# A change to a kernel

A Trainium2 kernel in Tile. Each change is traced through the code before it is run; then its result is given, and at the end why.

## The inputs

From the reference program:

~~~python
D_MODEL = 1024
BATCH = 1
SEQ = 512
DEPTH = 1
DEC_BATCH = 8
DEC_SEQ = 1
PAST_LEN = 4096
PAGE_SIZE = 128
RET_DK = 256
RET_HEADS = D_MODEL // 256
RET_DV = 2 * RET_DK
RET_QK = RET_HEADS * RET_DK
RET_V = RET_HEADS * RET_DV
RET_CHUNK = 128
ROPE_BASE = 10000.0
GM_GROUPS = 4
GM_WIDTH = D_MODEL
GM_CG = GM_WIDTH // GM_GROUPS
GM_CHUNK = 128
D_FF = ((8 * D_MODEL // 3 + 255) // 256) * 256
EPS = 1e-6
D_IN = 2 * RET_QK + 2 * RET_V + 2 * GM_WIDTH + 2 * D_MODEL
SPLIT_IDX = (
    RET_QK,
    2 * RET_QK,
    2 * RET_QK + RET_V,
    2 * RET_QK + 2 * RET_V,
    2 * RET_QK + 2 * RET_V + GM_WIDTH,
    2 * RET_QK + 2 * RET_V + 2 * GM_WIDTH,
    2 * RET_QK + 2 * RET_V + 2 * GM_WIDTH + D_MODEL,
)
kernel_name = "retention_gmlp_hybrid_step"
_drawn_inputs = setup_inputs
def setup_inputs(seed: int = 0) -> dict:
    key = jax.random.key(seed)
    ks = jax.random.split(key, 20)
    nrm = lambda k, shape, s: jax.random.normal(k, shape, jnp.float32) * s
    return {
        "x_prompt": nrm(ks[0], (BATCH, SEQ, D_MODEL), 1.0),
        "x_sample": nrm(ks[1], (DEC_BATCH, DEC_SEQ, D_MODEL), 1.0),
        "state_ret": nrm(ks[2], (DEPTH, DEC_BATCH, RET_HEADS, RET_DK, RET_DV), 0.5),
        "norm_mix_g": 1.0 + nrm(ks[3], (DEPTH, D_MODEL), 0.05),
        "w_in": nrm(ks[4], (DEPTH, D_MODEL, D_IN), D_MODEL ** -0.5),
        "w_ret_o": nrm(ks[5], (DEPTH, RET_V, D_MODEL), RET_V ** -0.5),
        "gm_ln_g": 1.0 + nrm(ks[6], (DEPTH, GM_WIDTH), 0.05),
        "gm_ln_b": nrm(ks[7], (DEPTH, GM_WIDTH), 0.02),
        "gm_ws": nrm(ks[8], (DEPTH, GM_GROUPS, GM_CHUNK, GM_CHUNK), GM_CHUNK ** -0.5),
        "gm_bs": 1.0 + nrm(ks[9], (DEPTH, GM_GROUPS, GM_CHUNK), 0.1),
        "w_gm_o": nrm(ks[10], (DEPTH, GM_WIDTH, D_MODEL), GM_WIDTH ** -0.5),
        "w_o": nrm(ks[11], (DEPTH, D_MODEL, D_MODEL), D_MODEL ** -0.5),
        "norm_ffn_g": 1.0 + nrm(ks[12], (DEPTH, D_MODEL), 0.05),
        "w_ffn_in": nrm(ks[13], (DEPTH, D_MODEL, 2 * D_FF), D_MODEL ** -0.5),
        "w_ffn_down": nrm(ks[14], (DEPTH, D_FF, D_MODEL), D_FF ** -0.5),
        "norm_final_g": 1.0 + nrm(ks[15], (D_MODEL,), 0.05),
    }
def setup_inputs(seed=0):
    import zlib
    import numpy as np
    out = dict(_drawn_inputs(seed))
    spreads = {}
    factors = {'gm_ln_b': 2.874}
    for name, (base, spread) in spreads.items():
        noise = np.random.default_rng([zlib.crc32(name.encode()), seed]).standard_normal(out[name].shape)
        drawn = base * np.exp(spread * noise) if base else spread * noise
        out[name] = __import__('jax').numpy.asarray(drawn.astype(out[name].dtype))
    for name, factor in factors.items():
        out[name] = (out[name] * factor).astype(out[name].dtype)
    return out
~~~

## The kernel

This version passes the check below. Parts that the changes do not touch are left out, as marked.

~~~python
from contextlib import ExitStack
import concourse.bass as bass
import concourse.tile as tile
from concourse import mybir
from concourse._compat import with_exitstack
F32 = mybir.dt.float32
F32R = mybir.dt.float32r
I32 = mybir.dt.int32
AF = mybir.ActivationFunctionType
ALU = mybir.AluOpType
P = 128
D = 1024
KT = D // P
NP = 512
NS = 8
T = NP + NS
HT = T // 2
H = 4
DK = 256
DV = 512
NC = 4
G = 4
FF = 2816
NF = FF // P
PAST = 4096
EPS = 1e-6
SQW = 72
def halves(ap):
    return ap.rearrange("p (a b) -> p a b", a=2)
@with_exitstack
def step_kernel(ctx: ExitStack, tc: tile.TileContext, io):
    nc = tc.nc
# ... lines 33 to 39 stand in the diff
    psa = ctx.enter_context(tc.tile_pool(name="psa", bufs=4, space=bass.MemoryType.PSUM))
    def ttile(name):
        return tmp.tile([P, T], F32, name=name, tag="tmp")
    def pair(name):
# ... lines 44 to 49 stand in the diff
        return psa.tile([P, 512], F32, name=name, tag="aux")
    def ev(ps):
        return ps[:, :, 0:HT]
    def split(hi, lo, src, hi_eng=None, lo_eng=None):
        if hi_eng is None:
            nc.scalar.copy(out=hi, in_=src)
# ... lines 56 to 73 stand in the diff
                )
    def small_rsqrt(v, n, parts=P):
        i0 = small.tile([P, 16], I32, name="rs_i0")[:parts, 0:n]
        y = small.tile([P, 16], I32, name="rs_y")[:parts, 0:n]
        t = small.tile([P, 16], F32, name="rs_t")[:parts, 0:n]
        nc.vector.tensor_scalar(out=i0, in0=v.bitcast(I32), scalar1=1, scalar2=None, op0=ALU.logical_shift_right)
        nc.vector.tensor_scalar(out=y, in0=i0, scalar1=-1.0, scalar2=float(0x5F3759DF), op0=ALU.mult, op1=ALU.add)
        y = y.bitcast(F32)
        for _ in range(3):
            nc.vector.scalar_tensor_tensor(out=t, in0=y, scalar=-0.5, in1=y, op0=ALU.mult, op1=ALU.mult)
# ... lines 84 to 96 stand in the diff
        nc.vector.scalar_tensor_tensor(out=t, in0=y, scalar=-0.5, in1=y, op0=ALU.mult, op1=ALU.mult)
        nc.vector.tensor_tensor(out=t, in0=t, in1=v, op=ALU.mult)
# ... lines 99 to 118 stand in the diff
    def scaled_split(pr, src, g):
        nc.scalar.activation(out=pr[:, 0, :], in_=src, func=AF.Copy, scale=g)
        nc.vector.scalar_tensor_tensor(
            out=pr[:, 1, :], in0=src, scalar=g, in1=pr[:, 0, :].bitcast(F32), op0=ALU.mult, op1=ALU.subtract
        )
    ones_r = const.tile([P, P], F32R, name="ones_r")
    nc.vector.memset(ones_r.bitcast(F32), 1.0)
    ones_f = const.tile([P, P], F32, name="ones_f")
    nc.vector.memset(ones_f, 1.0)
    gains = const.tile([P, 3, KT], F32, name="gains")
# ... lines 129 to 177 stand in the diff
            w = weights(io["w_ret_o"][h, m2], 8)
            for s in range(2):
                ps = acc_psum("ps_ro")
                for j in range(NC):
                    product(ps, w, 4 * s + j, gated[j], j == 0, j == NC - 1)
                if h == 0:
                    if s == 0:
                        br.append(wide(f"br{m2}"))
                    nc.scalar.copy(out=halves(br[m2][:, s, :]), in_=ev(ps))
                else:
                    dst = halves(br[m2][:, s, :])
# ... lines 189 to 269 stand in the diff
            for d in range(2):
                for a, b in ((kh, qh), (kh, ql), (kl, qh)):
                    nc.tensor.matmul(
                        ps[:, 0:n], a[:, d, s * P : (s + 1) * P], b[:, d, s * P : NP], start=i == 0, stop=i == 5
                    )
                    i += 1
# ... lines 276 to 383 stand in the diff
            nc.gpsimd.dma_start(out=t, in_=src.partition_broadcast(P))
            return t
        lng = bload("lng", [P, D], io["lng"])
        lnb = bload("lnb", [P, D], io["lnb"])
        bst = bload("bst", [P, G * P], io["bs"])
        ws00 = bload("ws00", [P, 2 * G], io["ws00"])
        wst = gp.tile([P, G, P], F32, name="wst")
        nc.gpsimd.dma_start(out=wst, in_=io["wsT"])
        nc.gpsimd.affine_select(
            out=wst, in_=wst, compare_op=ALU.is_ge, fill=0.0, base=0, pattern=[[0, G], [1, P]], channel_multiplier=-1
        )
        wsh = gp.tile([P, G, P], F32R, name="wsh")
        wsl = gp.tile([P, G, P], F32R, name="wsl")
        split(wsh, wsl, wst)
        gvt = [flat(wide(f"gvt{c}")) for c in range(NC)]
        gvs = gp.tile([NS, D], F32, name="gvs")
        for j in range(KT):
            pv = z_tile(56 + j, "ps_gv")
            t = ttile("gvf")
            nc.vector.tensor_tensor(out=halves(t), in0=ev(pv), in1=halves(rstd), op=ALU.mult)
            nc.scalar.activation(out=t, in_=t, func=AF.Gelu_apprx_tanh)
            ps = aux("ps_gvt")
            for c in range(NC):
                nc.tensor.transpose(out=ps[:, c * P : (c + 1) * P], in_=t[:, c * P : (c + 1) * P], identity=ident)
            ps2 = aux("ps_gvs")
            nc.tensor.matmul(ps2[0:NS, 0:P], t[:, NP:T], ident, start=True, stop=True)
            for c in range(NC):
# ... lines 411 to 417 stand in the diff
            mv = small.tile([P, 2], F32, name="mv", bufs=2)
            for i in range(2):
                nc.vector.bn_stats(out=st[:parts, i, :], in_=v[:, i * 512 : (i + 1) * 512])
            nc.vector.bn_aggr(out=mv[:parts], in_=st[:parts].rearrange("p a b -> p (a b)"))
            ve = small.tile([P, 1], F32, name="ve", bufs=2)
            nc.vector.tensor_scalar(out=ve[:parts], in0=mv[:parts, 1:2], scalar1=EPS, scalar2=None, op0=ALU.add)
            r = small_rsqrt(ve[:parts], 1, parts)
            nc.vector.tensor_scalar(
                out=v, in0=v, scalar1=mv[:parts, 0:1], scalar2=r, op0=ALU.subtract, op1=ALU.mult
# ... lines 427 to 436 stand in the diff
            for j2 in range(2):
                ps = aux("ps_mix")
                for jj in range(4):
                    j = 4 * j2 + jj
                    fs = slice(j * P, (j + 1) * P)
                    for n, (a, b) in enumerate(((hi, wsh), (hi, wsl), (lo, wsh))):
                        nc.tensor.matmul(
                            ps[:, jj * P : (jj + 1) * P], a[:, fs], b[:, j // 2, :], start=n == 0, stop=n == 2
                        )
                for i in range(2):
                    g = 2 * j2 + i
                    nc.vector.tensor_tensor(
                        out=mixed[g][:, :, c * P : (c + 1) * P],
                        in0=ps[:, i * 256 : (i + 1) * 256].rearrange("p (a t) -> p a t", a=2),
                        in1=bst[:, g * P : (g + 1) * P].unsqueeze(1).to_broadcast([P, 2, P]), op=ALU.add,
                    )
        ps = aux("ps_gst")
        for j in range(KT):
            nc.tensor.matmul(
                ps[:, j * NS : (j + 1) * NS], gvs[:, j * P : (j + 1) * P], ident[0:NS, 0:NS], start=True, stop=True
            )
        for j in range(KT):
            g = j // 2
            nc.vector.tensor_scalar(
                out=mixed[g][:, j % 2, NP:T], in0=ps[:, j * NS : (j + 1) * NS], scalar1=ws00[:, g : g + 1],
                scalar2=ws00[:, G + g : G + g + 1], op0=ALU.mult, op1=ALU.add,
            )
        gm = []
        for j in range(KT):
            pu = z_tile(48 + j, "ps_gu")
            u = ttile("gu")
            nc.vector.tensor_tensor(out=halves(u), in0=ev(pu), in1=halves(rstd), op=ALU.mult)
            nc.scalar.activation(out=u, in_=u, func=AF.Gelu_apprx_tanh)
            nc.gpsimd.tensor_tensor(out=u, in0=u, in1=mixed[j // 2][:, j % 2, :], op=ALU.mult)
            pr = pair(f"gm{j}")
            split(pr[:, 0, :], pr[:, 1, :], u)
            gm.append(pr)
# ... lines 474 to 487 stand in the diff
        ps = acc_psum("ps_gm")
        for kt in range(KT):
            product(ps, w, kt, gm[kt], kt == 0, kt == KT - 1)
        s = ttile("ms")
        nc.vector.tensor_tensor(out=halves(s), in0=ev(ps), in1=halves(sg[i // 2][:, i % 2, :]), op=ALU.mult)
        nc.gpsimd.tensor_tensor(out=s, in0=s, in1=br[i // 2][:, i % 2, :], op=ALU.add)
        pr = pair(f"m{i}")
        split(pr[:, 0, :], pr[:, 1, :], s)
        mm.append(pr)
    hs = []
    hg = []
    sq = const.tile([P, T], F32, name="sq")
    for i in range(KT):
        xt = ttile("xr")
        nc.sync.dma_start(out=xt, in_=io["xT"][i * P : (i + 1) * P, :])
        w = weights(io["w_o"][i], KT)
        ps = acc_psum("ps_wo")
        for kt in range(KT):
            product(ps, w, kt, mm[kt], kt == 0, kt == KT - 1)
        if i % 2 == 0:
            hs.append(wide(f"h{i // 2}"))
        hi = hs[i // 2][:, i % 2, :]
        nc.vector.tensor_tensor(out=halves(hi), in0=ev(ps), in1=halves(xt), op=ALU.add)
        pr = pair(f"hg{i}")
        scaled_split(pr, hi, gains[:, 1, i : i + 1])
        hg.append(pr)
        add_square(sq, hi, i == 0)
    def ffn_tile(m, name):
        w = weights(io["w_ffn_in"][m], KT)
        ps = acc_psum(name)
        for kt in range(KT):
            product(ps, w, kt, hg[kt], kt == 0, kt == KT - 1)
        return ps
    fp = ctx.enter_context(tc.tile_pool(name="fp", bufs=1))
    rstd = const.tile([P, T], F32, name="rstd")
    act = []
# ... lines 524 to 530 stand in the diff
        nc.scalar.activation(out=a, in_=a, func=AF.Silu)
        pu = ffn_tile(NF + i, "ps_fu")
        b = ttile("fb")
        nc.vector.tensor_tensor(out=halves(b), in0=ev(pu), in1=halves(rstd), op=ALU.mult)
        nc.gpsimd.tensor_tensor(out=a, in0=a, in1=b, op=ALU.mult)
# ... lines 536 to 560 stand in the diff
    import concourse.bacc as bacc
    from concourse.bass_utils import run_bass_kernel_spmd
    f = np.float32
    a = {k: np.asarray(v) for k, v in inputs.items()}
    def blocks(w, kt):
        k, m = w.shape
        return np.ascontiguousarray(w.reshape(kt, P, m // P, P).transpose(2, 1, 0, 3)).reshape(m // P, P, kt * P)
    arrays = {
        "xT": np.ascontiguousarray(np.concatenate([a["x_prompt"][0], a["x_sample"][:, 0]], 0).T),
        "st": np.ascontiguousarray(a["state_ret"][0]),
        "w_in": blocks(a["w_in"][0], KT),
        "w_ret_o": np.ascontiguousarray(
            a["w_ret_o"][0].reshape(H, NC, P, 4, 2, P).transpose(0, 3, 2, 4, 1, 5)
        ).reshape(H, 4, P, 8 * P),
        "w_gm_o": blocks(a["w_gm_o"][0], KT),
        "w_o": blocks(a["w_o"][0], KT),
        "w_ffn_in": blocks(a["w_ffn_in"][0], KT),
        "w_ffn_down": blocks(a["w_ffn_down"][0], NF),
        "gains": np.ascontiguousarray(
            np.stack([a["norm_mix_g"][0], a["norm_ffn_g"][0], a["norm_final_g"]]).reshape(3, KT, P).transpose(2, 0, 1)
# ... lines 581 to 587 left out
    inv = (10000.0 ** (-(np.arange(DK // 2) / (DK // 2)))).astype(f)
    pos = np.concatenate([np.arange(NP), np.full(NS, PAST)]).astype(f)
    ang = (pos[None, :] * inv[:, None]).astype(np.float64)
    arrays["cos"] = np.cos(ang).astype(f)
    arrays["sin"] = np.sin(ang).astype(f)
    gam = 1.0 - 2.0 ** (-5.0 - np.arange(H))
    diff = np.arange(NP)[None, :] - np.arange(P)[:, None]
    arrays["dec"] = np.where(diff >= 0, gam[:, None, None] ** np.maximum(diff, 0)[None], 0.0).astype(f) * f(DK**-0.5)
    age = NP - 1 - (np.arange(NC)[None, None, :] * P + np.arange(P)[:, None, None])
    arrays["kdec"] = ((gam[None, :, None] ** age) * DK**-0.5).astype(f).reshape(P, H * NC)
    arrays["ident"] = np.eye(P, dtype=f)
    arrays["sel"] = np.concatenate([np.eye(NS, dtype=f)] * 2)
    outs = {"yT": (D, T), "rsp": (H, DK, DV), "rss": (NS, H, DK, DV), "gmv": (NS, D)}
# ... lines 601 to 607 stand in the diff
    return (
        np.ascontiguousarray(y[:, 0:NP].T)[None],
        np.ascontiguousarray(y[:, NP:T].T)[:, None],
        res["out_rsp"][None, None],
        res["out_rss"][None],
        res["out_gmv"][None, :, None],
    )
~~~

## The check

Each version is built for the chip and then run in the instruction-level simulator with its race detector on. The run must end, and the outputs must be finite and agree with the reference within bounds. A version can fail by a data race, a semaphore race, a deadlock, NaN or inf, wrong values, a read of memory that it has not written, or a refusal by the build. The simulator fills memory that was never written with NaN and refuses most reads of bytes that still belong to an earlier tile. Tile gives a tile its slot at its first write; tiles of one tag take their slots in the order in which the code first writes them, while other ready work may be reordered; a deadlock over slots is found when the kernel is built.

## Change 1, to the kernel above

~~~diff
--- before.py
+++ after.py
@@ -33,7 +33,7 @@
     const = ctx.enter_context(tc.tile_pool(name="const", bufs=1))
     wp = ctx.enter_context(tc.tile_pool(name="wp", bufs=2))
     big = ctx.enter_context(tc.tile_pool(name="big", bufs=NBIG))
-    tmp = ctx.enter_context(tc.tile_pool(name="tmp", bufs=7))
+    tmp = ctx.enter_context(tc.tile_pool(name="tmp", bufs=NTMP))
     small = ctx.enter_context(tc.tile_pool(name="small", bufs=3))
     dram = ctx.enter_context(tc.tile_pool(name="dram", bufs=1, space=bass.MemoryType.DRAM))
     psm = ctx.enter_context(tc.tile_pool(name="psm", bufs=2, space=bass.MemoryType.PSUM))
@@ -44,6 +44,8 @@
         return big.tile([P, 2, T], F32R, name=name, tag="big")
     def wide(name, dt=F32):
         return big.tile([P, 2, T], dt, name=name, tag="big")
+    def flat(t):
+        return t.rearrange("p a b -> p (a b)")[:, 0:D]
     def acc_psum(name):
         return psm.tile([P, 2, 512], F32, name=name, tag="mm")
     def aux(name):
@@ -56,18 +58,24 @@
         else:
             hi_eng.tensor_copy(out=hi, in_=src)
         (lo_eng or nc.vector).tensor_tensor(out=lo, in0=src, in1=hi.bitcast(F32), op=ALU.subtract)
-    def weights(src, n):
+    def weights(src, n, cuts=(), keep=False):
         raw = wp.tile([P, 8 * P], F32, name="wraw", tag="wraw", bufs=3)
-        nc.sync.dma_start(out=raw[:, 0 : n * P], in_=src)
-        hi = wp.tile([P, 8 * P], F32R, name="whi", tag="whi")
-        lo = wp.tile([P, 8 * P], F32R, name="wlo", tag="wlo")
-        split(hi[:, 0 : n * P], lo[:, 0 : n * P], raw[:, 0 : n * P])
+        if keep:
+            hi, lo = flat(wide("khi", F32R)), flat(wide("klo", F32R))
+        else:
+            hi = wp.tile([P, 8 * P], F32R, name="whi", tag="whi")
+            lo = wp.tile([P, 8 * P], F32R, name="wlo", tag="wlo")
+        at = [0, *cuts, n]
+        for a, b in zip(at, at[1:]):
+            sl = slice(a * P, b * P)
+            nc.sync.dma_start(out=raw[:, sl], in_=src[:, sl])
+            split(hi[:, sl], lo[:, sl], raw[:, sl])
         return hi, lo
-    def product(ps, w, at, x, first, last):
+    def product(ps, w, at, x, first, last, fs=(0, 1)):
         sl = slice(at * P, (at + 1) * P)
         wh, wl = w[0][:, sl], w[1][:, sl]
         for n, (a, k) in enumerate(((wh, 0), (wh, 1), (wl, 0))):
-            for f in range(2):
+            for f in fs:
                 nc.tensor.matmul(
                     ps[:, f, 0:HT], a, x[:, k, f * HT : (f + 1) * HT],
                     start=first and n == 0, stop=last and n == 2,
@@ -84,13 +92,23 @@
             nc.vector.tensor_tensor(out=t, in0=t, in1=v, op=ALU.mult)
             nc.vector.scalar_tensor_tensor(out=y, in0=t, scalar=1.5, in1=y, op0=ALU.add, op1=ALU.mult)
         return y
-    def row_rstd(out, ps):
-        y = ttile("rr_y")
-        v = ttile("rr_v")
-        t = ttile("rr_t")
+    def stile(name, dt=F32):
+        return tmp.tile([P, T], dt, name=name, tag="stat", bufs=4)
+    def rsqrt_table():
+        one = small.tile([P, 1], F32, name="one", bufs=1)
+        nc.scalar.activation(out=one, in_=ones_f[:, 0:1], func=AF.Abs_reciprocal_sqrt)
+    def newton_rstd(out, ps, scale, n):
+        y, v, t = (stile(f"rr_{x}")[:, 0:n] for x in "yvt")
+        nc.vector.tensor_scalar(out=v, in0=ps, scalar1=scale, scalar2=EPS, op0=ALU.mult, op1=ALU.add)
+        nc.scalar.activation(out=y, in_=v, func=AF.Abs_reciprocal_sqrt)
+        nc.vector.scalar_tensor_tensor(out=t, in0=y, scalar=-0.5, in1=y, op0=ALU.mult, op1=ALU.mult)
+        nc.vector.tensor_tensor(out=t, in0=t, in1=v, op=ALU.mult)
+        nc.vector.scalar_tensor_tensor(out=out, in0=t, scalar=1.5, in1=y, op0=ALU.add, op1=ALU.mult)
+    def row_rstd(out, ps, width):
+        y, v, t = (stile(f"rr_{x}") for x in "yvt")
         for f in range(2):
             nc.vector.tensor_scalar(
-                out=v[:, f * HT : (f + 1) * HT], in0=ps[f][:, 0:HT], scalar1=1.0 / D, scalar2=EPS,
+                out=v[:, f * HT : (f + 1) * HT], in0=ps[f][:, 0:HT], scalar1=1.0 / width, scalar2=EPS,
                 op0=ALU.mult, op1=ALU.add,
             )
         nc.scalar.activation(out=y, in_=v, func=AF.Abs_reciprocal_sqrt)
@@ -99,20 +117,20 @@
         nc.vector.scalar_tensor_tensor(out=out, in0=t, scalar=1.5, in1=y, op0=ALU.add, op1=ALU.mult)
     def add_square(acc, src, first):
         if first:
-            nc.gpsimd.tensor_tensor(out=acc, in0=src, in1=src, op=ALU.mult)
+            nc.scalar.activation(out=acc, in_=src, func=AF.Square)
         else:
-            q = ttile("sq")
-            nc.gpsimd.tensor_tensor(out=q, in0=src, in1=src, op=ALU.mult)
+            q = stile("sqr")
+            nc.scalar.activation(out=q, in_=src, func=AF.Square)
             nc.gpsimd.tensor_tensor(out=acc, in0=acc, in1=q, op=ALU.add)
     def row_sums(acc):
-        pr = pair("sqp")
-        split(pr[:, 0, :], pr[:, 1, :], acc)
+        pr = [stile(f"sq{x}", F32R) for x in "hl"]
+        split(pr[0], pr[1], acc)
         out = []
         for f in range(2):
             ps = aux("ps_ss")
             for k in range(2):
                 nc.tensor.matmul(
-                    ps[:, 0:HT], ones_r, pr[:, k, f * HT : (f + 1) * HT], start=k == 0, stop=k == 1
+                    ps[:, 0:HT], ones_r, pr[k][:, f * HT : (f + 1) * HT], start=k == 0, stop=k == 1
                 )
             out.append(ps)
         return out
@@ -129,49 +147,68 @@
     nc.gpsimd.dma_start(out=gains, in_=io["gains"])
     def load(name, shape, src):
         t = const.tile(shape, F32, name=name)
-        nc.gpsimd.dma_start(out=t, in_=src)
+        nc.sync.dma_start(out=t, in_=src)
         return t
     rstd = const.tile([P, T], F32, name="rstd")
     sq = const.tile([P, T], F32, name="sq")
     xg = []
-    for kt in range(KT):
-        xt = ttile("xt")
+    xs = []
+    xw = []
+    def x_tile(kt):
+        if kt % 2 == 0:
+            xw.append(wide("xw"))
+        xt = xw[-1][:, kt % 2, :]
         nc.sync.dma_start(out=xt, in_=io["xT"][kt * P : (kt + 1) * P, :])
         pr = pair(f"xg{kt}")
         scaled_split(pr, xt, gains[:, 0, kt : kt + 1])
         xg.append(pr)
-        add_square(sq, xt, kt == 0)
-    cos_r = load("cos_r", [P, T], io["cos"])
-    sin_r = load("sin_r", [P, T], io["sin"])
-    ident = load("ident", [P, P], io["ident"])
-    sel = load("sel", [2 * NS, NS], io["sel"])
-    kdec = load("kdec", [P, NC * H], io["kdec"])
-    def z_tile(m, name):
-        w = weights(io["w_in"][m], KT)
+        xs.append(xt)
+    def z_tile(m, name, w=None):
+        w = w or weights(io["w_in"][m], KT)
         ps = acc_psum(name)
         for kt in range(KT):
             product(ps, w, kt, xg[kt], kt == 0, kt == KT - 1)
         return ps
+    rsqrt_table()
+    x_tile(0)
+    w_first = [weights(io["w_in"][0], KT, (2, 4))]
+    x_tile(1)
+    x_tile(2)
+    w_first.append(weights(io["w_in"][1], KT, (4,)))
+    for kt in range(3, KT):
+        x_tile(kt)
+    for kt in range(KT):
+        add_square(sq, xs[kt], kt == 0)
+    cos_r = load("cos_r", [P, T], io["cos"])
+    sin_r = load("sin_r", [P, T], io["sin"])
+    ident = load("ident", [P, P], io["ident"])
+    kdec = load("kdec", [P, NC * H], io["kdec"])
+    sel = load("sel", [2 * NS, NS], io["sel"])
     def first_stats():
-        row_rstd(rstd, row_sums(sq))
+        row_rstd(rstd, row_sums(sq), D)
         nc.vector.tensor_tensor(out=cos_r, in0=cos_r, in1=rstd, op=ALU.mult)
         nc.vector.tensor_tensor(out=sin_r, in0=sin_r, in1=rstd, op=ALU.mult)
-    scratch = [dram.tile([NC, NS, P], F32, name=f"vscr{h}") for h in range(H)]
+    scratch = [dram.tile([NS, NC, P], F32, name=f"vscr{h}") for h in range(H)]
     br = []
-    def rotated(base, name, stats=False):
-        p1 = z_tile(base, f"{name}1")
-        if stats:
-            first_stats()
-        p2 = z_tile(base + 1, f"{name}2")
+    def rotated(base, name, first=False):
+        def turns(i, src):
+            c, s = (tmp.tile([P, T], F32, name=f"r{x}", tag="rope", bufs=4) for x in "cs")
+            nc.vector.tensor_tensor(out=halves(c), in0=src, in1=halves(cos_r), op=ALU.mult)
+            nc.vector.tensor_tensor(out=halves(s), in0=src, in1=halves(sin_r), op=ALU.mult)
+            return c, s
+        if first:
+            raw = wide("raw")
+            for i in range(2):
+                ps = z_tile(base + i, f"{name}{i}", w_first and w_first.pop(0))
+                nc.scalar.copy(out=halves(raw[:, i, :]), in_=ev(ps))
+            if name == "q":
+                first_stats()
+            (a, c), (b, d) = (turns(i, halves(raw[:, i, :])) for i in range(2))
+        else:
+            (a, c), (b, d) = (turns(i, ev(z_tile(base + i, f"{name}{i}"))) for i in range(2))
         out = wide(f"{name}f")
-        a, b = ttile("ra"), ttile("rb")
-        nc.vector.tensor_tensor(out=halves(a), in0=ev(p1), in1=halves(cos_r), op=ALU.mult)
-        nc.vector.tensor_tensor(out=halves(b), in0=ev(p2), in1=halves(sin_r), op=ALU.mult)
-        nc.gpsimd.tensor_tensor(out=out[:, 0, :], in0=a, in1=b, op=ALU.subtract)
-        a, b = ttile("rc"), ttile("rd")
-        nc.vector.tensor_tensor(out=halves(a), in0=ev(p1), in1=halves(sin_r), op=ALU.mult)
-        nc.vector.tensor_tensor(out=halves(b), in0=ev(p2), in1=halves(cos_r), op=ALU.mult)
-        nc.gpsimd.tensor_tensor(out=out[:, 1, :], in0=a, in1=b, op=ALU.add)
+        nc.gpsimd.tensor_tensor(out=out[:, 0, :], in0=a, in1=d, op=ALU.subtract)
+        nc.gpsimd.tensor_tensor(out=out[:, 1, :], in0=c, in1=b, op=ALU.add)
         return out
     def gate_out(h, gated):
         for m2 in range(KT // 2):
@@ -189,81 +226,49 @@
                     nc.vector.tensor_tensor(out=dst, in0=ev(ps), in1=dst, op=ALU.add)
     def head(h, prev, dec, qst):
         gamma = 1.0 - 2.0 ** (-5 - h)
-        dtab = const.tile([P, NP], F32, name="dtab", bufs=2)
-        nc.gpsimd.dma_start(out=dtab, in_=io["dec"][h])
-        qf = rotated(2 * h, "q", stats=h == 0)
+        qf = rotated(2 * h, "q", first=h == 0)
         qh, ql = wide("qh", F32R), wide("ql", F32R)
         split(qh[:, :, 0:NP], ql[:, :, 0:NP], qf[:, :, 0:NP])
-        for d in range(2):
-            for b in range(NS):
-                c = qst[:, d, b, b : b + NS + 1 : NS]
-                nc.vector.tensor_copy(out=c[:, 0:1], in_=qf[:, d, NP + b : NP + b + 1])
-                nc.vector.tensor_tensor(
-                    out=c[:, 1:2], in0=qf[:, d, NP + b : NP + b + 1], in1=c[:, 0:1].bitcast(F32), op=ALU.subtract
-                )
+        qs_hi, qs_lo = (
+            qst[:, :, i : i + (NS - 1) * (SQW + 1) + 1 : SQW + 1] for i in (0, NS)
+        )
+        nc.vector.tensor_copy(out=qs_hi, in_=qf[:, :, NP:T])
+        nc.vector.tensor_tensor(out=qs_lo, in0=qf[:, :, NP:T], in1=qs_hi.bitcast(F32), op=ALU.subtract)
         if prev is not None:
-            gate_out(h - 1, prev)
-        kf = rotated(8 + 2 * h, "k")
+            prev.stats()
+        kf = rotated(8 + 2 * h, "k", first=h == 0)
         kh, kl = wide("kh", F32R), wide("kl", F32R)
         split(kh[:, :, 0:NP], kl[:, :, 0:NP], kf[:, :, 0:NP])
         ks = small.tile([P, 2, NS], F32, name="ks", bufs=2)
-        nc.vector.tensor_scalar(
-            out=ks, in0=kf[:, :, NP:T], scalar1=DK**-0.5, scalar2=None, op0=ALU.mult
-        )
+        nc.vector.tensor_scalar(out=ks, in0=kf[:, :, NP:T], scalar1=DK**-0.5, scalar2=None, op0=ALU.mult)
+        dtab = const.tile([P, NP], F32, name="dtab")
+        nc.sync.dma_start(out=dtab, in_=io["dec"][h])
         kth, ktl = wide("kth", F32R), wide("ktl", F32R)
-        for c2 in range(2):
-            ps = aux("ps_kt")
-            for cc in range(2):
-                c = 2 * c2 + cc
-                for d in range(2):
-                    nc.tensor.transpose(
-                        out=ps[:, cc * DK + d * P : cc * DK + (d + 1) * P],
-                        in_=kf[:, d, c * P : (c + 1) * P], identity=ident,
+        def keys_by_token():
+            for c2 in range(2):
+                ps = aux("ps_kt")
+                for cc in range(2):
+                    c = 2 * c2 + cc
+                    for d in range(2):
+                        nc.tensor.transpose(
+                            out=ps[:, cc * DK + d * P : cc * DK + (d + 1) * P],
+                            in_=kf[:, d, c * P : (c + 1) * P], identity=ident,
+                        )
+                for cc in range(2):
+                    c = 2 * c2 + cc
+                    src = ps[:, cc * DK : (cc + 1) * DK]
+                    dst = slice(cc * DK, (cc + 1) * DK)
+                    g = kdec[:, h * NC + c : h * NC + c + 1]
+                    nc.scalar.activation(out=kth[:, c2, dst], in_=src, func=AF.Copy, scale=g)
+                    nc.vector.scalar_tensor_tensor(
+                        out=ktl[:, c2, dst], in0=src, scalar=g, in1=kth[:, c2, dst].bitcast(F32),
+                        op0=ALU.mult, op1=ALU.subtract,
                     )
-            for cc in range(2):
-                c = 2 * c2 + cc
-                src = ps[:, cc * DK : (cc + 1) * DK]
-                dst = slice(cc * DK, (cc + 1) * DK)
-                g = kdec[:, h * NC + c : h * NC + c + 1]
-                nc.scalar.activation(out=kth[:, c2, dst], in_=src, func=AF.Copy, scale=g)
-                nc.vector.scalar_tensor_tensor(
-                    out=ktl[:, c2, dst], in0=src, scalar=g, in1=kth[:, c2, dst].bitcast(F32),
-                    op0=ALU.mult, op1=ALU.subtract,
-                )
-        vt = [wide(f"vt{i}", F32R) for i in range(4)]
-        vs = small.tile([P, NC, NS], F32, name="vs", bufs=2)
-        for j in range(NC):
-            pv = z_tile(16 + 4 * h + j, "ps_v")
-            vf = ttile("vf")
-            nc.vector.tensor_tensor(out=halves(vf), in0=ev(pv), in1=halves(rstd), op=ALU.mult)
-            nc.vector.tensor_copy(out=vs[:, j, :], in_=vf[:, NP:T])
-            ps = aux("ps_vt")
-            for c in range(NC):
-                nc.tensor.transpose(out=ps[:, c * P : (c + 1) * P], in_=vf[:, c * P : (c + 1) * P], identity=ident)
-            for c2 in range(2):
-                src = ps[:, c2 * 256 : (c2 + 1) * 256].rearrange("p (a b) -> p a b", a=2)
-                hi = vt[2 * c2][:, :, j * P : (j + 1) * P]
-                lo = vt[2 * c2 + 1][:, :, j * P : (j + 1) * P]
-                split(hi, lo, src)
-        def vtile(c, k):
-            return vt[2 * (c // 2) + k][:, c % 2, 0:DV]
-        ps = aux("ps_vs")
-        nc.tensor.matmul(ps[0 : NC * NS, 0:P], vs.rearrange("p j b -> p (j b)"), ident, start=True, stop=True)
-        vrow = small.tile([NC * NS, P], F32, name="vrow", bufs=2)
-        nc.scalar.copy(out=vrow, in_=ps[0 : NC * NS, 0:P])
-        nc.gpsimd.dma_start(out=scratch[h].rearrange("j b c -> (j b) c"), in_=vrow)
         sch = wide("sch", F32R), wide("sch2", F32R)
         scl = wide("scl", F32R), wide("scl2", F32R)
         def score(s, k):
-            t = (sch, scl)[k]
-            if s == 0:
-                return t[0][:, 0, 0:512]
-            if s == 1:
-                return t[0][:, 1, 0:384]
-            if s == 2:
-                return t[1][:, 0, 0:256]
-            return t[1][:, 1, 0:128]
-        for s in range(NC):
+            return (sch, scl)[k][s // 2][:, s % 2, 0 : NP - s * P]
+        def scores(s):
             n = NP - s * P
             ps = aux("ps_sc")
             i = 0
@@ -276,108 +281,160 @@
             st = ttile("sct")
             nc.vector.tensor_tensor(out=st[:, 0:n], in0=ps[:, 0:n], in1=dtab[:, 0:n], op=ALU.mult)
             split(score(s, 0), score(s, 1), st[:, 0:n])
+        vt = [wide(f"vt{i}", F32R) for i in range(4)]
+        vs = small.tile([P, NC, NS], F32, name="vs", bufs=2)
+        def vtile(c, k):
+            return vt[2 * (c // 2) + k][:, c % 2, 0:DV]
+        def value(j):
+            pv = z_tile(16 + 4 * h + j, "ps_v")
+            vf = ttile("vf")
+            nc.vector.tensor_tensor(out=halves(vf), in0=ev(pv), in1=halves(rstd), op=ALU.mult)
+            nc.vector.tensor_copy(out=vs[:, j, :], in_=vf[:, NP:T])
+            return vf
+        def value_by_token(j, vf):
+            ps = aux("ps_vt")
+            for c in range(NC):
+                nc.tensor.transpose(out=ps[:, c * P : (c + 1) * P], in_=vf[:, c * P : (c + 1) * P], identity=ident)
+            for c2 in range(2):
+                src = ps[:, c2 * 256 : (c2 + 1) * 256].rearrange("p (a b) -> p a b", a=2)
+                hi = vt[2 * c2][:, :, j * P : (j + 1) * P]
+                lo = vt[2 * c2 + 1][:, :, j * P : (j + 1) * P]
+                split(hi, lo, src)
+        if prev is not None:
+            gated = prev.gated()
+        v0 = value(0)
+        v1 = value(1)
+        if prev is not None:
+            gate_out(h - 1, gated)
+        keys_by_token()
+        value_by_token(0, v0)
+        scores(0)
+        scores(1)
+        v2 = value(2)
+        value_by_token(1, v1)
+        scores(2)
+        scores(3)
+        v3 = value(3)
+        value_by_token(2, v2)
+        ps = aux("ps_vs")
+        nc.tensor.matmul(ps[0 : NC * NS, 0:P], vs.rearrange("p j b -> p (j b)"), ident, start=True, stop=True)
+        vrow = small.tile([NC * NS, P], F32, name="vrow", bufs=2)
+        nc.scalar.copy(out=vrow, in_=ps[0 : NC * NS, 0:P])
+        nc.gpsimd.dma_start(out=scratch[h].rearrange("b j c -> j b c"), in_=vrow)
+        gts = []
+        def gate(j):
+            pg = z_tile(32 + 4 * h + j, "ps_g")
+            if j % 2 == 0:
+                gts.append(wide("gt"))
+            g = gts[-1][:, j % 2, :]
+            nc.vector.tensor_tensor(out=halves(g), in0=ev(pg), in1=halves(rstd), op=ALU.mult)
+            nc.scalar.activation(out=g, in_=g, func=AF.Silu)
+            return g
+        def sample(b, pso):
+            S = dec.tile([P, 2, DV], F32, name="S", bufs=3)
+            nc.sync.dma_start(out=S, in_=io["st"][b, h].rearrange("(a p) v -> p a v", p=P))
+            vb = dec.tile([P, DV], F32, name="vb", bufs=2)
+            nc.gpsimd.dma_start(out=vb, in_=scratch[h][b].rearrange("j c -> (j c)").partition_broadcast(P))
+            for d in range(2):
+                kv = dec.tile([P, DV], F32, name="kv", bufs=2)
+                nc.scalar.activation(out=kv, in_=vb, func=AF.Copy, scale=ks[:, d, b : b + 1])
+                nc.vector.scalar_tensor_tensor(
+                    out=S[:, d, :], in0=S[:, d, :], scalar=gamma, in1=kv, op0=ALU.mult, op1=ALU.add
+                )
+                sh = dec.tile([P, DV], F32R, name="sh", bufs=2)
+                sl = dec.tile([P, DV], F32R, name="sl", bufs=2)
+                split(sh, sl, S[:, d, :], lo_eng=(nc.vector, nc.gpsimd)[d])
+                for x, part in enumerate((sh, sl)):
+                    nc.tensor.matmul(
+                        pso[0:SQW, :], qst[:, d, b * SQW : (b + 1) * SQW], part,
+                        start=b == 0 and d == 0 and x == 0, stop=b == NS - 1 and d == 1 and x == 1,
+                    )
+            nc.gpsimd.dma_start(out=io["rss"][b, h].rearrange("(a p) v -> p a v", p=P), in_=S)
         of = [wide("of0"), wide("of1")]
-        ss = small.tile([P, NC], F32, name="ss", bufs=2)
-        for c in range(NC):
+        def output(j):
             ps = aux("ps_o")
             i = 0
-            for s in range(c + 1):
+            for s in range(NC):
                 for k, l in ((0, 0), (0, 1), (1, 0)):
                     nc.tensor.matmul(
-                        ps, score(s, k)[:, (c - s) * P : (c - s + 1) * P], vtile(s, l),
-                        start=i == 0, stop=i == 3 * c + 2,
+                        ps[:, s * P : NP], vtile(s, l)[:, j * P : (j + 1) * P], score(s, k),
+                        start=i == 0, stop=i == 11,
                     )
                     i += 1
-            dst = of[c // 2][:, c % 2, 0:DV]
-            nc.vector.tensor_copy(out=dst, in_=ps)
-            junk = ttile("junk")
-            nc.scalar.activation(out=junk[:, 0:DV], in_=dst, func=AF.Square, accum_out=ss[:, c : c + 1])
-        nc.vector.tensor_scalar(out=ss, in0=ss, scalar1=1.0 / DV, scalar2=EPS, op0=ALU.mult, op1=ALU.add)
-        rs = small_rsqrt(ss, NC)
-        for c in range(NC):
-            dst = of[c // 2][:, c % 2, 0:DV]
-            nc.vector.tensor_scalar(out=dst, in0=dst, scalar1=rs[:, c : c + 1], scalar2=None, op0=ALU.mult)
-        sf = wide("sf")
-        for d in range(2):
-            ps = aux("ps_s")
-            i = 0
-            for c in range(NC):
-                ksl = slice((c % 2) * DK + d * P, (c % 2) * DK + (d + 1) * P)
-                for a, l in ((kth, 0), (kth, 1), (ktl, 0)):
-                    nc.tensor.matmul(ps, a[:, c // 2, ksl], vtile(c, l), start=i == 0, stop=i == 11)
-                    i += 1
-            nc.scalar.copy(out=sf[:, d, 0:DV], in_=ps)
-        nc.gpsimd.dma_start(out=io["rsp"][h].rearrange("(a p) v -> p a v", p=P), in_=sf[:, :, 0:DV])
+            nc.scalar.copy(out=of[j // 2][:, j % 2, 0:NP], in_=ps)
+        def last_state():
+            sf = wide("sf")
+            for d in range(2):
+                ps = aux("ps_s")
+                i = 0
+                for c in range(NC):
+                    ksl = slice((c % 2) * DK + d * P, (c % 2) * DK + (d + 1) * P)
+                    for a, l in ((kth, 0), (kth, 1), (ktl, 0)):
+                        nc.tensor.matmul(ps, a[:, c // 2, ksl], vtile(c, l), start=i == 0, stop=i == 11)
+                        i += 1
+                nc.scalar.copy(out=sf[:, d, 0:DV], in_=ps)
+            nc.gpsimd.dma_start(out=io["rsp"][h].rearrange("(a p) v -> p a v", p=P), in_=sf[:, :, 0:DV])
+        gt = [gate(0)]
+        value_by_token(3, v3)
         pso = aux("pso")
-        for b in range(NS):
-            S = dec.tile([P, 2, DV], F32, name="S", bufs=3)
-            nc.gpsimd.dma_start(out=S, in_=io["st"][b, h].rearrange("(a p) v -> p a v", p=P))
-            vb = dec.tile([P, NC, P], F32, name="vb", bufs=2)
-            nc.gpsimd.dma_start(out=vb, in_=scratch[h][:, b, :].partition_broadcast(P))
-            kv = dec.tile([P, 2, DV], F32, name="kv", bufs=1)
-            for d in range(2):
-                nc.scalar.activation(
-                    out=kv[:, d, :], in_=vb.rearrange("p j c -> p (j c)"), func=AF.Copy, scale=ks[:, d, b : b + 1]
-                )
-            nc.vector.scalar_tensor_tensor(out=S, in0=S, scalar=gamma, in1=kv, op0=ALU.mult, op1=ALU.add)
-            nc.gpsimd.dma_start(out=io["rss"][b, h].rearrange("(a p) v -> p a v", p=P), in_=S)
-            sh = dec.tile([P, 2, DV], F32R, name="sh", bufs=1)
-            sl = dec.tile([P, 2, DV], F32R, name="sl", bufs=1)
-            split(sh, sl, S)
-            for d in range(2):
-                for x, part in enumerate((sh, sl)):
-                    nc.tensor.matmul(
-                        pso[0:SQW, :], qst[:, d, b, :], part[:, d, :],
-                        start=b == 0 and d == 0 and x == 0, stop=b == NS - 1 and d == 1 and x == 1,
-                    )
-        orow = small.tile([2 * NS, DV], F32, name="orow", bufs=1)
+        for b in range(2):
+            sample(b, pso)
+        output(0)
+        output(1)
+        gt.append(gate(1))
+        for b in range(2, 4):
+            sample(b, pso)
+        output(2)
+        output(3)
+        gt.append(gate(2))
+        for b in range(4, 6):
+            sample(b, pso)
+        gt.append(gate(3))
+        rsqrt_table()
+        for b in range(6, 8):
+            sample(b, pso)
+        last_state()
+        orow = ttile("orow")[0 : 2 * NS, 0:DV]
         nc.scalar.copy(out=orow, in_=pso[0 : 2 * NS, :])
         ps = aux("ps_ot")
         for j in range(NC):
             nc.tensor.matmul(ps[:, j * NS : (j + 1) * NS], orow[:, j * P : (j + 1) * P], sel, start=True, stop=True)
-        os_ = small.tile([P, NC, NS], F32, name="os_", bufs=2)
-        osq = small.tile([P, NC, NS], F32, name="osq", bufs=2)
-        nc.vector.tensor_copy(out=os_.rearrange("p j b -> p (j b)"), in_=ps[:, 0 : NC * NS])
-        nc.vector.tensor_tensor(out=osq, in0=os_, in1=os_, op=ALU.mult)
-        ps = aux("ps_oq")
-        nc.tensor.matmul(ps[:, 0 : NC * NS], ones_f, osq.rearrange("p j b -> p (j b)"), start=True, stop=True)
-        so = small.tile([P, NS], F32, name="so", bufs=2)
-        nc.vector.tensor_reduce(
-            out=so, in_=ps[:, 0 : NC * NS].rearrange("p (j b) -> p b j", j=NC), axis=mybir.AxisListType.X, op=ALU.add
-        )
-        nc.vector.tensor_scalar(out=so, in0=so, scalar1=1.0 / DV, scalar2=EPS, op0=ALU.mult, op1=ALU.add)
-        ro = small_rsqrt(so, NS)
-        for j in range(NC):
-            nc.vector.tensor_tensor(out=os_[:, j, :], in0=os_[:, j, :], in1=ro, op=ALU.mult)
-        gated = []
-        for j in range(NC):
-            pg = z_tile(32 + 4 * h + j, "ps_g")
-            gt = ttile("gt")
-            nc.vector.tensor_tensor(out=halves(gt), in0=ev(pg), in1=halves(rstd), op=ALU.mult)
-            nc.scalar.activation(out=gt, in_=gt, func=AF.Silu)
-            ps = aux("ps_oT")
-            for c in range(NC):
-                nc.tensor.transpose(
-                    out=ps[:, c * P : (c + 1) * P], in_=of[c // 2][:, c % 2, j * P : (j + 1) * P], identity=ident
-                )
-            nc.vector.tensor_tensor(out=gt[:, 0:NP], in0=gt[:, 0:NP], in1=ps, op=ALU.mult)
-            nc.vector.tensor_tensor(out=gt[:, NP:T], in0=gt[:, NP:T], in1=os_[:, j, :], op=ALU.mult)
-            pr = pair(f"gated{j}")
-            split(pr[:, 0, :], pr[:, 1, :], gt)
-            gated.append(pr)
-        return gated
-    gated = None
+        for i in range(2):
+            nc.vector.tensor_copy(
+                out=of[i][:, :, NP:T], in_=ps[:, 2 * i * NS : 2 * (i + 1) * NS].rearrange("p (j b) -> p j b", j=2)
+            )
+        class Gating:
+            def stats(self):
+                s, q = stile("oss"), stile("osq")
+                nc.scalar.activation(out=s, in_=of[0][:, 0, :], func=AF.Square)
+                for j in range(1, NC):
+                    if j > 1:
+                        q = stile("osq")
+                    nc.scalar.activation(out=q, in_=of[j // 2][:, j % 2, :], func=AF.Square)
+                    nc.vector.tensor_tensor(out=s, in0=s, in1=q, op=ALU.add)
+                self.ro = stile("ro")
+                row_rstd(self.ro, row_sums(s), DV)
+                for j in range(NC):
+                    nc.gpsimd.tensor_tensor(out=gt[j], in0=gt[j], in1=of[j // 2][:, j % 2, :], op=ALU.mult)
+            def gated(self):
+                out = []
+                for j in range(NC):
+                    nc.vector.tensor_tensor(out=gt[j], in0=gt[j], in1=self.ro, op=ALU.mult)
+                    pr = pair(f"gated{j}")
+                    split(pr[:, 0, :], pr[:, 1, :], gt[j])
+                    out.append(pr)
+                return out
+        return Gating()
+    gating = None
     with tc.tile_pool(name="dec", bufs=1) as dec:
-        qst = dec.tile([P, 2, NS, SQW], F32R, name="qst")
+        qst = dec.tile([P, 2, NS * SQW], F32R, name="qst")
         nc.vector.memset(qst.bitcast(F32), 0.0)
         for h in range(H):
-            gated = head(h, gated, dec, qst)
+            gating = head(h, gating, dec, qst)
     def sig_gate(m, name, out):
         pa = z_tile(m, name)
         nc.vector.tensor_tensor(out=halves(out), in0=ev(pa), in1=halves(rstd), op=ALU.mult)
         nc.scalar.activation(out=out, in_=out, func=AF.Sigmoid)
-    def flat(t):
-        return t.rearrange("p a b -> p (a b)")[:, 0:D]
     def gmlp(gp):
         def bload(name, shape, src):
             t = gp.tile(shape, F32, name=name)
@@ -411,7 +468,11 @@
                 eng = nc.scalar.copy if c % 2 else nc.vector.tensor_copy
                 eng(out=gvt[c][:, j * P : (j + 1) * P], in_=ps[:, c * P : (c + 1) * P])
             nc.scalar.copy(out=gvs[:, j * P : (j + 1) * P], in_=ps2[0:NS, 0:P])
-            if j == 1:
+            if j == 0:
+                gating.stats()
+            if j == 2:
+                gated = gating.gated()
+            if j == 4:
                 gate_out(H - 1, gated)
         def layer_norm(v, parts):
             st = small.tile([P, 2, 6], F32, name="bst6", bufs=2)
@@ -427,10 +488,17 @@
             )
             nc.gpsimd.tensor_tensor(out=v, in0=v, in1=lng[:parts], op=ALU.mult)
             nc.gpsimd.tensor_tensor(out=v, in0=v, in1=lnb[:parts], op=ALU.add)
+        def ret_gate(i):
+            s = ttile("sa")
+            sig_gate(64 + i, "ps_ar", s)
+            dst = br[i // 2][:, i % 2, :]
+            nc.gpsimd.tensor_tensor(out=dst, in0=dst, in1=s, op=ALU.mult)
         mixed = [wide(f"mix{i}") for i in range(KT // 2)]
         layer_norm(gvs, NS)
         nc.gpsimd.dma_start(out=io["gmv"], in_=gvs)
         for c in range(NC):
+            ret_gate(2 * c)
+            ret_gate(2 * c + 1)
             layer_norm(gvt[c], P)
             hi, lo = flat(wide("gvh", F32R)), flat(wide("gvl", F32R))
             split(hi, lo, gvt[c])
@@ -474,14 +542,10 @@
         return gm
     with tc.tile_pool(name="gp", bufs=1) as gp:
         gm = gmlp(gp)
-    for i in range(KT):
-        s = ttile("sa")
-        sig_gate(64 + i, "ps_ar", s)
-        dst = br[i // 2][:, i % 2, :]
-        nc.gpsimd.tensor_tensor(out=dst, in0=dst, in1=s, op=ALU.mult)
     sg = [wide(f"sg{i}") for i in range(KT // 2)]
     for i in range(KT):
         sig_gate(72 + i, "ps_ag", sg[i // 2][:, i % 2, :])
+    rsqrt_table()
     mm = []
     for i in range(KT):
         w = weights(io["w_gm_o"][i], KT)
@@ -524,7 +588,7 @@
     for i in range(NF):
         pg = ffn_tile(i, "ps_fg")
         if i == 0:
-            row_rstd(rstd, row_sums(sq))
+            row_rstd(rstd, row_sums(sq), D)
             sq = const.tile([P, T], F32, name="sq")
         a = ttile("fa")
         nc.vector.tensor_tensor(out=halves(a), in0=ev(pg), in1=halves(rstd), op=ALU.mult)
@@ -536,25 +600,55 @@
         pr = fp.tile([P, 2, T], F32R, name=f"act{i}") if i < NFP else pair(f"act{i}")
         split(pr[:, 0, :], pr[:, 1, :], a)
         act.append(pr)
-    for i in range(KT):
-        ps = acc_psum("ps_fd")
+    def down(i, ps):
+        ws = []
         for k0 in range(0, NF, 8):
             n = min(8, NF - k0)
-            w = weights(io["w_ffn_down"][i][:, k0 * P : (k0 + n) * P], n)
-            for k in range(n):
-                product(ps, w, k, act[k0 + k], k0 + k == 0, k0 + k == NF - 1)
+            ws += [(weights(io["w_ffn_down"][i][:, k0 * P : (k0 + n) * P], n, keep=i == KT - 1), k) for k in range(n)]
+            if i < KT - 1:
+                for k in range(k0, k0 + n):
+                    product(ps, *ws[k], act[k], k == 0, k == NF - 1)
+        if i == KT - 1:
+            for f in range(2):
+                for k in range(NF):
+                    product(ps, *ws[k], act[k], k == 0, k == NF - 1, (f,))
+    rsqrt_table()
+    hn = []
+    for i in range(KT - 1):
+        ps = acc_psum("ps_fd")
+        down(i, ps)
         hi = hs[i // 2][:, i % 2, :]
         nc.vector.tensor_tensor(out=halves(hi), in0=ev(ps), in1=halves(hi), op=ALU.add)
         add_square(sq, hi, i == 0)
-    rstd = const.tile([P, T], F32, name="rstd")
-    row_rstd(rstd, row_sums(sq))
-    for i in range(KT):
-        y = ttile("y")
+        nc.scalar.activation(out=hi, in_=hi, func=AF.Copy, scale=gains[:, 2, i : i + 1])
+        hn.append(hi)
+    i = KT - 1
+    hi = hs[i // 2][:, i % 2, :]
+    ps = acc_psum("ps_fd")
+    down(i, ps)
+    for f in range(2):
+        cols = slice(f * HT, (f + 1) * HT)
+        nc.vector.tensor_tensor(out=hi[:, cols], in0=ps[:, f, 0:HT], in1=hi[:, cols], op=ALU.add)
+        q = ttile("sq")[:, 0:HT]
+        nc.scalar.activation(out=q, in_=hi[:, cols], func=AF.Square)
+        st = aux("ps_ss")
+        nc.tensor.matmul(st[:, 0:HT], ones_f, sq[:, cols], start=True, stop=False)
+        nc.tensor.matmul(st[:, 0:HT], ones_f, q, start=False, stop=True)
+        r = ttile("r3")[:, 0:HT]
+        newton_rstd(r, st[:, 0:HT], 1.0 / D, HT)
         nc.vector.scalar_tensor_tensor(
-            out=y, in0=hs[i // 2][:, i % 2, :], scalar=gains[:, 2, i : i + 1], in1=rstd, op0=ALU.mult, op1=ALU.mult
+            out=hi[:, cols], in0=hi[:, cols], scalar=gains[:, 2, i : i + 1], in1=r, op0=ALU.mult, op1=ALU.mult
         )
-        nc.sync.dma_start(out=io["yT"][i * P : (i + 1) * P, :], in_=y)
+        for k in range(KT - 1):
+            y = hn[k][:, cols]
+            eng = nc.gpsimd if k % 3 == 2 else nc.vector
+            eng.tensor_tensor(out=y, in0=y, in1=r, op=ALU.mult)
+        for k in range(KT // 2):
+            nc.sync.dma_start(
+                out=io["yT"].rearrange("(k a p) t -> k p a t", p=P, a=2)[k][:, :, cols], in_=hs[k][:, :, cols]
+            )
 NBIG = 26
+NTMP = 5
 NFP = 8
 def kernel(**inputs):
     import numpy as np
@@ -601,7 +695,7 @@
     nc = bacc.Bacc("TRN2", target_bir_lowering=False, num_devices=1)
     io = {k: nc.dram_tensor(f"in_{k}", v.shape, F32, kind="ExternalInput").ap() for k, v in arrays.items()}
     io |= {k: nc.dram_tensor(f"out_{k}", s, F32, kind="ExternalOutput").ap() for k, s in outs.items()}
-    with tile.TileContext(nc) as tc:
+    with tile.TileContext(nc, schedule_with_timeline_sim=True) as tc:
         step_kernel(tc, io)
     res = run_bass_kernel_spmd(nc, [{f"in_{k}": v for k, v in arrays.items()}], core_ids=[0]).results[0]
     y = res["out_yT"]
~~~

### Trace

1. The hunks in order.
 - `tmp` goes from 7 buffers to `NTMP` = 5, and `flat` moves up.
 - `weights` gains cuts and `keep`, which puts hi and lo in tag "big". `product` gains `fs`.
 - Tag "stat" (4 buffers) is new. `newton_rstd`, `row_rstd`, `add_square` and `row_sums` use it.
 - The x tiles become `xw` wides in "big", and some loads move to sync.
 - `scratch` becomes [NS, NC, P]. `rotated` uses tag "rope" (4 buffers) and `raw`.
 - The head is reordered: `qst` is flat, outputs are dv-major, and a `Gating` class appears.
 - `ret_gate` moves into `gmlp`.
 - The down projection and the final normalisation are rewritten.

2. Space. T = 520, so a row tile is 2080 B and a wide is 4160 B.
 - const: 512+512+96+4·2080+512+32+64+2048 = 12096.
 - wp: 12288+8192+8192 = 28672.
 - big: 26·4160 = 108160.
 - tmp: (5+4+4)·2080 = 27040.
 - small: about 2272 with each tile rounded to 32 B.
 - dec: S 12288, four doubled 2048 B tags 16384, `qst` 4608, together 33280. fp is 8·4160 = 33280 and is not open together with dec; gp is smaller.
 - The sum is 211520 B. The Trainium skill's SBUF page gives about 208 KiB usable, 212992 B. It fits by about 1,300 B, as far as the printed tiles show.
 - PSUM is 2·2 + 4 = 8 banks.

3. Start. `weights(io["w_in"][0], KT, (2, 4))` cuts at 0, 2, 4, 8, and every column of raw, hi and lo is written. `w_first` fills both whi slots, and `z_tile(base + i, ...)` with base 0 consumes them in order. At the k rotation `w_first` is empty, so `w or weights(...)` loads fresh ones. `first_stats` runs on name "q" before `turns` uses `cos_r`. The sum `sq` is complete by then.

4. Rotation. a = x1·cos, c = x1·sin, b = x2·cos, d = x2·sin; the outputs are a−d and c+b, as before. Four rope tiles per call fit four slots, and the two gpsimd operations free them.

5. `qst`. The slice starts at 0 or 8, step 73, stop 512 or 520, eight elements within 576. Element b lies at 72b+b (+8), which is column b or b+8 of the block `b * SQW`. That equals the old placement. The memset covers the rest.

6. Does "big" run out in a middle head?
 - Start: xg 8, br 4, previous of 2 and gt 2 = 16. qf, qh, ql make 19.
 - After `prev.stats()` and the splits, qf and of go: 16. kf, kh, kl: 19. `gated` pairs: 23, then gt goes: 21.
 - `gate_out` frees four: 17. kth, ktl: 19, and kf goes: 18. vt at `value_by_token(0, v0)`: 22. scores(0): 24; scores(2): 26, exactly `NBIG`.
 - Then q and k go: 22. gt, of0, of1: 25; score tiles go: 21; second gt 22; sf 23.
 - Head 1 writes br in `gate_out` with 17 live, giving 21. Head 0 has the four xw tiles freed by `add_square`. No shortage.

7. Later "big" use. gmlp peaks at 16+4 gvt = 20, then 22 with gated pairs; the mix phase reaches 22; gm gives 24; sg with xg, br, gm gives 24. mm with br, gm, sg gives 24. The ffn holds hs 4, hg 8 and act 22−8 = 14, which is 26. All within the limit.

8. "stat". `stats` holds s and one osq, then s with sqh and sql, then v, y, t and ro: four. ro survives to `gated`, with no other stat tile between. The peak is four. aux: pso stays from sample 0 to orow, leaving three; `row_sums` takes two. "tmp" holds at most two or three of v0 to v3 and one `sct`.

9. Values in `output`. Keys s contract `vtile(s, l)[:, j*P:(j+1)*P]` with `score(s, k)`, into columns s·128 to 512. s = 0 starts over all 512 columns, so later narrower matmuls add where the bits are set. `stop=i == 11` covers only the last 128 columns; the PSUM page says `last_mm` has no observable effect. The result is dv by token, so `gt` multiplies directly. The sample columns 512 to 519 of `of` come from `ps` before `stats` reads whole rows. `1.0 / width` with DV matches the old norm.

10. `scratch`. The write goes to `rearrange("b j c -> j b c")`, shape [4, 8, 128], from `vrow` [32, 128]. The counts agree and row j·8+b maps to (j, b). Whether the builder demands equal ranks is not printed, and the Trainium skill does not say; this stays an open risk. The reader `scratch[h][b]` as (j c) is 512 contiguous values, the right order for `vb`.

11. Down projection. `ws += [(weights(...), k) for k in range(n)]` calls `weights` anew for every k: 22 loads per output row block, not 3. Values are still right, since `product` takes block k of its own copy. Can slots deadlock?
 - For i < 7, whi has two slots and eight tiles are written before the products in code order. The third whi needs the first one's product, which reads only whi 1, wlo 1 and act[0] and is ready; it may be reordered ahead. No cycle.
 - For i = 7, `keep` asks 44 wides with 26−4−14 = 8 free, four pairs. The f = 0 products 0..3 run, and product 4 waits for its pair. Slot release needs the f = 1 products 0..3. Those write `ps[:, 1, 0:HT]`, another bank from f = 0, and depend on nothing pending. As ready work they can go first, freeing the pairs. Then pairs 4..7 follow likewise, to 21. The loads are wasteful, but no cycle of dependencies forms.

12. Tail. For k < 7, hi is squared into `sq` before its in-place gain scaling. For i = 7, `q` is added by a second matmul with start=False on the same columns. `r` multiplies all eight. The last uses `gains[:, 2, i : i + 1]`. `halves`-sized columns 0:260 and 260:520 are all stored by `hs[k][:, :, cols]`. gpsimd touches only SBUF. Vector reads one PSUM operand, and the f = 1 matmuls are in a different bank from the f = 0 read.

13. Weighing. No wrong value, unwritten read or overflow was found. The riskiest new access is the repeated `weights(..., keep=i == KT - 1)`, closed by the f = 1 products being independent of f = 0 (`for f in fs` writing `ps[:, f, 0:HT]`). Remaining doubt: that reordering, the rank of the scratch DMA, and the margin of about 1,300 B of space. The forecast is a pass.

Verdict before the run: it passes the check (chance of passing: 62 in 100).

### Result

The version deadlocked.

~~~text
DeadlockException: Deadlock detected!
Tile khi_13655 (needed by I-13658, InstTensorCopy from kernel.py::57) is waiting for a slot of tag 'big' of pool 'big' (bufs=26); all of that tag's slots are held by act10_10427, act11_10546, act12_10665, act13_10784, act14_10903, act15_11022, act16_11141, act17_11260, act18_11379, act19_11498, act20_11617, act21_11736, act8_10189, act9_10308, h0_8640, h1_8767, h2_8896, h3_9025, khi_13631, khi_13637, khi_13643, khi_13649, klo_13632, klo_13638, klo_13644, klo_13650.
Tile wraw_13672 (needed by I-13675, InstDMACopy from kernel.py::71) is waiting for a slot of tag 'wraw' (without tag= or offset=, a tile's tag is its name) of pool 'wp' (bufs=3); all of that tag's slots are held by wraw_13654, wraw_13660, wraw_13666.
If the tiles on a line above must be live at the same time, raise bufs= for their tag or give some of them another tag.
  line 698, in kernel: with tile.TileContext(nc, schedule_with_timeline_sim=True) as tc:
~~~

## Trying a fix

Step 11 counted the repeated `weights` calls but wrongly cleared them. In the `big` line 14 act tiles, 4 h tiles and four khi/klo pairs fill 26 slots; khi_13655, of the fifth call, waits. In the `wraw` line wraw_13654, wraw_13660 and wraw_13666 wait for their splits, so wraw_13672, of the eighth call, is stuck too. The comprehension added in `down` calls `weights` for each k, so `keep` asks for 44 wides in 8 free slots. A pair's last reader is its f = 1 product, written after all 22 f = 0 products, the fifth of which needs the missing pair; the message shows that step 11's reordering did not rescue it. A repair must load each `k0` block once and share it among its n entries. More buffers would only feed duplicates.

~~~diff
--- before.py
+++ after.py
@@ -605,5 +605,6 @@
         for k0 in range(0, NF, 8):
             n = min(8, NF - k0)
-            ws += [(weights(io["w_ffn_down"][i][:, k0 * P : (k0 + n) * P], n, keep=i == KT - 1), k) for k in range(n)]
+            w = weights(io["w_ffn_down"][i][:, k0 * P : (k0 + n) * P], n, keep=i == KT - 1)
+            ws += [(w, k) for k in range(n)]
             if i < KT - 1:
                 for k in range(k0, k0 + n):
~~~

The last row block now takes three pairs: 14 act, 4 h and 6 weight wides are 24 of 26 slots, and its three raw tiles fit three buffers. For i < 7 each pair is used before the next load, so two whi slots serve. Entry k still holds its block and its offset, so values are unchanged. The tail needs at most four stat and four tmp tiles. What remains is a race or a wrong value that the deadlock hid; the trace found none. Chance of passing: 85 in 100.

The patched version passed the check.

The run confirms that one load per `k0` block removes the deadlock, and the check found no second fault behind it; the patched version was not run on a chip. The patch cures the fault, adds no order and gives up nothing the change needs. The try's "must" is too strong: running both `fs` halves for each `k` would also release pairs, but would drop the split by `f` and keep the duplicate loads.

## Why change 1 failed

Tiles that must be live together may not outnumber their tag's slots, and a slot returns only after its tile's last access, here a read. Before the change, `w = weights(...)` ran once per `k0`, and `product` read both halves before the next block, so early copies were released in written order. That TensorE keeps the written order of the two passes is likely; the message names slots, not that edge.

On a chip. The build stops while the instructions are being ordered, so no program exists and nothing reaches a chip.

The trace in hindsight. Step 11 went wrong. It counted the wides against the free slots correctly, then closed on "As ready work they can go first, freeing the pairs", assuming without proof that f = 1 matmuls overtake blocked f = 0 matmuls. Different banks show that no data dependency joins the passes, not that the scheduler reorders matmuls on one engine. Step 13 rested the verdict on this.

The same step's case i < 7 works with the matmuls in their written order, since `product` there uses both f before moving to the next copy; the message agrees, as the build reached the last row block. Its wording "may be reordered ahead" holds there: the eight copies of a group stand before its first product, and that product must run before the third copy gets a slot, but it passes only loads and splits of other engines, not another matmul.

The risks step 13 left open, the scratch DMA's rank and the margin of about 1,300 B, stand unchanged in the patched version and did not stop it.

To carry over. When a helper that allocates tiles moves inside a comprehension or a loop, count the tiles that its calls allocate against the free slots of the tag. If the count exceeds them and a later pass rereads the early tiles, walk the passes in written order rather than rely on the later pass being moved ahead.
